# A change to a kernel

A Trainium2 kernel in Tile. Each change is traced through the code before it is run; then its result is given, and at the end why.

## The inputs

From the reference program:

~~~python
D_MODEL = 2048
BATCH = 1
SEQ = 256
DEPTH = 1
D_SSM = 1024
SSM_GROUP = 16
N_SSM_GROUPS = D_SSM // SSM_GROUP
SSM_STATE = 64
DT_MIN = 1e-3
DT_MAX = 1e-1
N_HEADS = 8
HEAD_DIM = 128
D_ATT = N_HEADS * HEAD_DIM
Q_BLOCK = 128
N_BRANCHES = 2
D_IN_PROJ = D_SSM + 3 * D_ATT + N_BRANCHES * D_MODEL
N_EXPERT_GROUPS = 4
EXPERTS_PER_GROUP = 8
N_EXPERTS = N_EXPERT_GROUPS * EXPERTS_PER_GROUP
TOP_K_IN_GROUP = 2
D_FF_EXPERT = 512
EPS = 1e-6
kernel_name = "hybrid_s5_stickbreaking_hmoe_block"
~~~

The reference program's inputs, by name, type and shape:

~~~text
x: float32 [1, 256, 2048]
attn_norm_g: float32 [1, 2048]
w_in: float32 [1, 2048, 8192]
lambda_re: float32 [1, 64, 64]
lambda_im: float32 [1, 64, 64]
log_dt: float32 [1, 64]
ssm_b_re: float32 [1, 64, 64, 16]
ssm_b_im: float32 [1, 64, 64, 16]
ssm_c_re: float32 [1, 64, 16, 64]
ssm_c_im: float32 [1, 64, 16, 64]
ssm_d: float32 [1, 1024]
w_glu: float32 [1, 1024, 1024]
q_norm_g: float32 [1, 128]
k_norm_g: float32 [1, 128]
w_branch_ssm: float32 [1, 1024, 2048]
w_branch_att: float32 [1, 1024, 2048]
w_out: float32 [1, 2048, 2048]
ffn_norm_g: float32 [1, 2048]
router_group_w: float32 [1, 2048, 4]
router_group_b: float32 [1, 4]
router_expert_w: float32 [1, 2048, 32]
router_expert_b: float32 [1, 32]
expert_w_gate: float32 [1, 32, 2048, 512]
expert_w_up: float32 [1, 32, 2048, 512]
expert_w_down: float32 [1, 32, 512, 2048]
~~~

## The kernel

This version passes the check below.

~~~python
import math
from contextlib import ExitStack
import concourse.bass as bass
import concourse.tile as tile
from concourse import mybir
from concourse._compat import with_exitstack
from concourse.masks import make_identity
F32 = mybir.dt.float32
F32R = mybir.dt.float32r
I32 = mybir.dt.int32
AF = mybir.ActivationFunctionType
OP = mybir.AluOpType
AX = mybir.AxisListType
PSUM = bass.MemoryType.PSUM
P = 128
T = 256
D = 2048
EPS = 1e-6
NE = 32
CAP = 32
BIG = 1.0e4
NEG = -1.0e30
MAGIC = 12582912.0
class Meter:
    def __init__(self, eng, load, key):
        self.eng, self.load, self.key = eng, load, key
    def __getattr__(self, name):
        f = getattr(self.eng, name)
        def call(out, *args, **kw):
            n = 1
            for d in out.shape[1:]:
                n *= d
            if self.key == "vec":
                fast = name in ("tensor_scalar", "tensor_copy")
                size = n
                if name == "tensor_reduce":
                    size = 1
                    for d in args[0].shape[1:]:
                        size *= d
                t = 0.065 + size * (0.00055 if fast else 0.00105)
            elif self.key == "act":
                t = 0.1 + n * 0.00085
            elif name == "transpose":
                t = 0.11
            elif args[1].dtype == F32R:
                t = max(n, 256) / 2400.0
            else:
                t = 4 * n / 2400.0 * (out.shape[0] / 128.0)
                if out.shape[0] == P and n <= 256:
                    t += 0.107
            self.load[self.key] += t
            return f(out, *args, **kw)
        return call
@with_exitstack
def hybrid_block(ctx, tc, A, out):
    nc = tc.nc
    load = {"vec": 0.0, "act": 0.0, "pe": 0.0}
    vec = Meter(nc.vector, load, "vec")
    act = Meter(nc.scalar, load, "act")
    pe = Meter(nc.tensor, load, "pe")
    sp, pool = nc.sync, nc.gpsimd
    U = [ctx.enter_context(tc.tile_pool(name=f"u{i}", bufs=1)) for i in range(10)]
    def unit(i, shape, dt, name):
        return U[i].tile(shape, dt, name=name, tag="u")
    def slot(h, shape, dt, name):
        return U[6].tile(shape, dt, name=name, tag=f"h{h}")
    cp = ctx.enter_context(tc.tile_pool(name="cp", bufs=1))
    wctx = ExitStack()
    wp = wctx.enter_context(tc.tile_pool(name="wp", bufs=3))
    pacc = ctx.enter_context(tc.tile_pool(name="pacc", bufs=4, space=PSUM))
    pbg = ctx.enter_context(tc.tile_pool(name="pbg", bufs=2, space=PSUM))
    ctx.enter_context(tc.manual_schedule())
    def acc_tile(name="acc"):
        return pacc.tile([P, 512], F32, name=name, tag="acc")
    def bg_tile(k):
        return pbg.tile([P, 512], F32, name="bg" + "ab"[k], tag="bg" + "ab"[k])
    blocks = []
    def add_block(src, nk, begin, mm, fin):
        blocks.append((src, nk, begin, mm, fin))
    subs = []
    raw_t, hl_t = {}, {}
    def dma(i):
        if i >= len(subs):
            return
        src, s = subs[i][:2]
        raw_t[i] = wp.tile([P, 2, 512], F32, name="raw", tag="raw")
        sp.dma_start(raw_t[i], src[:, 2 * s:2 * s + 2, :])
    def split(i):
        if i >= len(subs):
            return
        raw = raw_t.pop(i)
        h = wp.tile([P, 2, 512], F32R, name="wh", tag="wh")
        l = wp.tile([P, 2, 512], F32R, name="wl", tag="wl")
        act.copy(h, raw)
        vec.tensor_tensor(l, raw, h, op=OP.subtract)
        hl_t[i] = (h, l)
    xh = unit(0, [P, 16, T], F32R, "xh")
    xl = unit(1, [P, 16, T], F32R, "xl")
    xT = unit(4, [P, 16, T], F32, "xT")
    g1 = cp.tile([P, 16], F32, name="g1")
    small = cp.tile([P, 3, 32], F32, name="lamdt")
    dsk = cp.tile([P, 8], F32, name="dsk")
    qkg = cp.tile([P, 2], F32, name="qkg")
    g2 = cp.tile([P, 16], F32, name="g2")
    wrg = cp.tile([P, 16, 36], F32, name="wrg")
    rbias = cp.tile([P, 36], F32, name="rbias")
    ident = cp.tile([P, P], F32, name="ident")
    make_identity(nc, ident)
    ones = cp.tile([P, P], F32, name="ones")
    pool.memset(ones, 1.0)
    uge = cp.tile([P, P], F32, name="uge")
    pool.affine_select(out=uge, in_=ones, pattern=[[-1, P]], compare_op=OP.is_ge, fill=0.0,
                       base=0, channel_multiplier=1)
    ult = cp.tile([P, P], F32, name="ult")
    pool.affine_select(out=ult, in_=ones, pattern=[[1, P]], compare_op=OP.is_gt, fill=0.0,
                       base=0, channel_multiplier=-1)
    nmask = cp.tile([P, P], F32, name="nmask")
    pool.memset(nmask, 0.0)
    pool.affine_select(out=nmask, in_=nmask, pattern=[[1, P]], compare_op=OP.is_gt, fill=NEG,
                       base=0, channel_multiplier=-1)
    iota = cp.tile([P, 32], F32, name="iota")
    pool.iota(iota, pattern=[[1, 32]], base=0, channel_multiplier=0, allow_small_or_imprecise_dtypes=True)
    iotan = cp.tile([P, 32], F32, name="iotan")
    vec.tensor_scalar(iotan, iota, -BIG, None, op0=OP.add)
    desc = cp.tile([P, 8], F32, name="desc")
    vec.tensor_scalar(desc, iota[:, 0:8], -1.0, 8.0, op0=OP.mult, op1=OP.add)
    def rsqrt(y, v, t):
        act.activation(t, v, AF.Sqrt)
        vec.reciprocal(y, t)
        vec.tensor_tensor(t, y, y, op=OP.mult)
        vec.tensor_tensor(t, t, v, op=OP.mult)
        vec.tensor_scalar(t, t, -0.5, 1.5, op0=OP.mult, op1=OP.add)
        vec.tensor_tensor(y, y, t, op=OP.mult)
    rstd = cp.tile([P, 2], F32, name="rstd")
    rstdB = cp.tile([P, T], F32, name="rstdB")
    uy = unit(2, [P, 2, 8, T], F32, "uy")
    uT, yT = uy[:, 0], uy[:, 1]
    prog = {"step": 0}
    def b_orient(src, nk, lh, ll, fin, flag=None):
        st = {}
        def begin():
            if flag:
                need(flag)
            st["a"] = [acc_tile() for _ in range(2)]
        def mm(s, h, l):
            for kk in range(2):
                k = 2 * s + kk
                for t in range(2):
                    a = st["a"][t]
                    tt = slice(t * P, t * P + P)
                    pe.matmul(a, lh(k)[:, tt], h[:, kk], start=(k == 0), stop=False)
                    pe.matmul(a, lh(k)[:, tt], l[:, kk], start=False, stop=False)
                    pe.matmul(a, ll(k)[:, tt], h[:, kk], start=False, stop=(k == nk - 1))
        add_block(src, nk, begin, mm, lambda: fin(st["a"]))
    def a_orient(src, nk, rh, rl, fin, banks, flag=None):
        st = {}
        def begin():
            if flag:
                need(flag)
            st["a"] = banks()
        def mm(s, h, l):
            for kk in range(2):
                k = 2 * s + kk
                for m in range(4):
                    a = st["a"][m][:, 0:T]
                    mc = slice(m * P, m * P + P)
                    pe.matmul(a, h[:, kk, mc], rh(k), start=(k == 0), stop=False)
                    pe.matmul(a, h[:, kk, mc], rl(k), start=False, stop=False)
                    pe.matmul(a, l[:, kk, mc], rh(k), start=False, stop=(k == nk - 1))
        add_block(src, nk, begin, mm, lambda: fin(st["a"]))
    acc4 = lambda: [acc_tile() for _ in range(4)]
    bg4 = lambda: [bg_tile(0), bg_tile(0), bg_tile(1), bg_tile(1)]
    def u_fin(n):
        def f(a):
            for m in range(4):
                vec.tensor_tensor(uT[:, 4 * n + m, :], a[m][:, 0:T], rstdB, op=OP.mult)
            if n == 1:
                prog["u"] = True
        return f
    for n in range(2):
        a_orient(A["win"][n], 16, lambda k: xh[:, k], lambda k: xl[:, k], u_fin(n), bg4 if n == 0 else acc4)
    S = {}
    def qkv_fin(which, half):
        def f(a):
            if which == 0 and half == 0:
                S["vq"] = unit(9, [P, 4, 1024], F32, "vq")
                S["qk"] = unit(3, [P, 2, 2, 1024], F32, "qk")
            if which == 2 and half == 0:
                S["v"] = S["vq"][:, 0:2]
            for t in range(2):
                dst = (S["v"][:, t] if which == 2 else S["qk"][:, which, t])[:, 512 * half:512 * half + 512]
                act.activation(dst, a[t], AF.Copy, scale=rstd[:, t:t + 1])
            prog[("qkv", which, half)] = True
        return f
    for which in range(3):
        for half in range(2):
            b_orient(A["win"][2 + 2 * which + half], 16, lambda k: xh[:, k], lambda k: xl[:, k], qkv_fin(which, half))
    def gate_fin(which, n):
        def f(a):
            if n == 0:
                need("qkT" if which == 1 else "att")
                S["gate", which] = unit(3 if which == 1 else 4, [P, 2, D], F32, f"gate{which}")
            for t in range(2):
                act.activation(S["gate", which][:, t, 512 * n:512 * n + 512], a[t], AF.Sigmoid,
                               scale=rstd[:, t:t + 1])
        return f
    for n in range(4):
        b_orient(A["win"][12 + n], 16, lambda k: xh[:, k], lambda k: xl[:, k], gate_fin(1, n))
    YA = {}
    def att_fin(n):
        def f(a):
            c = slice(512 * n, 512 * n + 512)
            for t in range(2):
                g = S["gate", 1][:, t, c]
                vec.tensor_tensor(g, a[t], g, op=OP.mult)
        return f
    for n in range(4):
        b_orient(A["wba"][n], 8, lambda k: YA[k][0], lambda k: YA[k][1], att_fin(n), "att")
    for n in range(4):
        b_orient(A["win"][8 + n], 16, lambda k: xh[:, k], lambda k: xl[:, k], gate_fin(0, n))
    def glu_fin(n):
        def f(a):
            if n == 0:
                ys = unit(7, [P, 2, 8, T], F32R, "ys")
                S["ys"] = (ys[:, 0], ys[:, 1])
            for m in range(4):
                b = 4 * n + m
                act.activation(uT[:, b], a[m][:, 0:T], AF.Sigmoid)
                vec.tensor_tensor(uT[:, b], uT[:, b], yT[:, b], op=OP.mult)
                act.copy(S["ys"][0][:, b], uT[:, b])
                vec.tensor_tensor(S["ys"][1][:, b], uT[:, b], S["ys"][0][:, b], op=OP.subtract)
        return f
    for n in range(2):
        a_orient(A["wglu"][n], 8, lambda k: S["z"][0][:, k], lambda k: S["z"][1][:, k], glu_fin(n), acc4, "z")
    def ssm_fin(n):
        def f(a):
            c = slice(512 * n, 512 * n + 512)
            if n == 0:
                S["mh"] = unit(0, [P, 16, T], F32R, "mh")
                S["ml"] = unit(1, [P, 16, T], F32R, "ml")
            for t in range(2):
                g = S["gate", 0][:, t, c]
                m = S["gate", 1][:, t, c]
                vec.tensor_tensor(g, a[t], g, op=OP.mult)
                vec.tensor_tensor(m, m, g, op=OP.add)
            for t in range(2):
                later(1, lambda t=t: merge_tr(n, t))
        return f
    def merge_tr(n, t):
        ps = bg_tile(t)
        for i in range(4):
            k = 4 * n + i
            pe.transpose(ps[:, P * i:P * i + P], S["gate", 1][:, t, P * k:P * k + P], ident)
        tt = slice(P * t, P * t + P)
        pv = ps.rearrange("p (i c) -> p i c", i=4)
        act.copy(S["mh"][:, 4 * n:4 * n + 4, tt], pv)
        vec.tensor_tensor(S["ml"][:, 4 * n:4 * n + 4, tt], pv, S["mh"][:, 4 * n:4 * n + 4, tt], op=OP.subtract)
    for n in range(4):
        b_orient(A["wbs"][n], 8, lambda k: S["ys"][0][:, k], lambda k: S["ys"][1][:, k], ssm_fin(n))
    ssq = cp.tile([P, 2, 4], F32, name="ssq")
    def out_fin(n):
        def f(a):
            c = slice(512 * n, 512 * n + 512)
            x2 = S["x2"]
            if n == 0:
                xt2 = unit(2, [P, 4, 4, T], F32, "xt2")
                S["xt2"] = [xt2[:, i] for i in range(4)]
                S["lg"] = [bg_tile(1), bg_tile(1)]
            for t in range(2):
                vec.tensor_tensor(x2[:, t, c], x2[:, t, c], a[t], op=OP.add)
            for t in range(2):
                later(1, lambda t=t: x2_tr(n, t))
            for t in range(2):
                later(2, lambda t=t: route_mm(n, t))
        return f
    def x2_tr(n, t):
        ps = bg_tile(0)
        for i in range(4):
            k = 4 * n + i
            pe.transpose(ps[:, P * i:P * i + P], S["x2"][:, t, P * k:P * k + P], ident)
        act.copy(S["xt2"][n][:, :, P * t:P * t + P], ps.rearrange("p (i c) -> p i c", i=4))
        junk = slot(n, [P, 512], F32, "junk")
        act.activation(junk, S["x2"][:, t, 512 * n:512 * n + 512], AF.Square, accum_out=ssq[:, t, n:n + 1])
    def route_mm(n, t):
        for i in range(4):
            k = 4 * n + i
            pe.matmul(S["lg"][t][:, 0:36], S["xt2"][n][:, i, P * t:P * t + P], wrg[:, k], start=(k == 0), stop=(k == 15))
    for n in range(4):
        b_orient(A["wout"][n], 16, lambda k: S["mh"][:, k], lambda k: S["ml"][:, k], out_fin(n))
    for bi, (src, nk, begin, mm, fin) in enumerate(blocks):
        for s in range(nk // 2):
            subs.append((src, s, nk, begin, mm, fin))
    def x_prep(c):
        ks = slice(4 * c, 4 * c + 4)
        for k in range(4 * c, 4 * c + 4):
            vec.tensor_scalar(xT[:, k], xT[:, k], g1[:, k:k + 1], None, op0=OP.mult)
        act.copy(xh[:, ks], xT[:, ks])
        vec.tensor_tensor(xl[:, ks], xT[:, ks], xh[:, ks], op=OP.subtract)
    sp.dma_start(g1, A["g1"])
    sp.dma_start(xT[:, 0:4], A["xT"][:, 0:4])
    dma(0)
    dma(1)
    for c in range(1, 4):
        sp.dma_start(xT[:, 4 * c:4 * c + 4], A["xT"][:, 4 * c:4 * c + 4])
        if c == 1:
            dma(2)
    x_prep(0)
    split(0)
    dma(3)
    split(1)
    dma(4)
    BC = unit(8, [P, 8, 32, 16], F32, "BC")
    xtok = unit(3, [P, 2, D], F32, "xtok")
    def side_loads():
        pool.dma_start(BC[:, 0:4], A["bc"])
        pool.dma_start(dsk, A["ssm_d"])
        pool.dma_start(qkg, A["qkg"])
        pool.dma_start(g2, A["g2"])
        pool.dma_start(wrg, A["wr"])
        pool.dma_start(rbias, A["rb"])
        prog["side"] = True
    rtmp = cp.tile([P, 3, 2], F32, name="rtmp")
    def init_stats():
        pool.dma_start(small, A["lamdt"])
        pool.dma_start(xtok[:, 0], A["x"][0])
        yield 0
        yield 0
        pool.dma_start(xtok[:, 1], A["x"][1])
        yield 0
        yield 0
        side_loads()
        yield 0
        for t in range(2):
            act.activation(xtok[:, t], xtok[:, t], AF.Square, accum_out=rtmp[:, 0, t:t + 1])
        vec.tensor_scalar(rtmp[:, 1], rtmp[:, 0], 1.0 / D, EPS, op0=OP.mult, op1=OP.add)
        rsqrt(rstd, rtmp[:, 1], rtmp[:, 2])
        yield 2.0
        ps = acc_tile()
        for t in range(2):
            pe.transpose(ps[:, P * t:P * t + P], rstd[:, t:t + 1].to_broadcast([P, P]), ident)
        vec.tensor_copy(rstdB, ps[:, 0:T])
        prog["rsb"] = True
        yield 0.5
        vec.tensor_tensor(wrg, wrg, g2[:, :, None].to_broadcast([P, 16, 36]), op=OP.mult)
        vec.tensor_scalar(qkg[:, 0:1], qkg[:, 0:1], float(P) ** -0.5, None, op0=OP.mult)
        yield 0.8
    coef = [cp.tile([P, 2, 2, 16], F32, name=f"coef{h}") for h in range(2)]
    prod = [cp.tile([P, 2, 2, 16], F32, name=f"prod{h}") for h in range(2)]
    def scan(Vs):
        at = [1, 1]
        while ("V", 0) not in prog:
            yield 0
        yield -1
        while min(at) < P:
            on = [h for h in range(2) if ("V", h) in prog and at[h] < P]
            for h in on:
                X, c = Vs[h], at[h]
                vec.tensor_tensor(prod[h], X[:, c - 1][:, :, None, :].to_broadcast([P, 2, 2, 16]), coef[h], op=OP.mult)
            for k in range(2):
                for h in on:
                    X, c = Vs[h], at[h]
                    vec.tensor_tensor(X[:, c], X[:, c], prod[h][:, k], op=OP.add)
            for h in on:
                at[h] += 1
            yield 1 if on else 0
        prog["scan"] = True
    def ssm():
        sm = unit(7, [P, 40, 32], F32, "sm")
        smi = cp.tile([P, 32], I32, name="smi")
        cnt = [0]
        def new():
            cnt[0] += 1
            return sm[:, cnt[0] - 1]
        def tt(o, a, b, op):
            vec.tensor_tensor(o, a, b, op=op)
            return o
        def mul(a, b, o=None):
            return tt(new() if o is None else o, a, b, OP.mult)
        def dexp(x):
            xc, n, r, p = new(), new(), new(), new()
            vec.tensor_scalar(xc, x, -87.0, 88.0, op0=OP.max, op1=OP.min)
            vec.tensor_scalar(n, xc, 1.0 / math.log(2.0), MAGIC, op0=OP.mult, op1=OP.add)
            vec.tensor_scalar(n, n, -MAGIC, None, op0=OP.add)
            vec.scalar_tensor_tensor(r, n, -0.693359375, xc, op0=OP.mult, op1=OP.add)
            vec.scalar_tensor_tensor(r, n, 2.12194440e-4, r, op0=OP.mult, op1=OP.add)
            vec.tensor_scalar(p, r, 1.0 / 5040, None, op0=OP.mult)
            for c in (1.0 / 720, 1.0 / 120, 1.0 / 24, 1.0 / 6, 0.5, 1.0):
                vec.scalar_tensor_tensor(p, p, c, r, op0=OP.add, op1=OP.mult)
            vec.tensor_scalar(p, p, 1.0, None, op0=OP.add)
            vec.tensor_scalar(n, n, 127.0, 8388608.0, op0=OP.add, op1=OP.mult)
            vec.tensor_copy(smi, n)
            return mul(p, smi.bitcast(F32))
        lr, li, ldt = small[:, 0], small[:, 1], small[:, 2]
        dt = dexp(ldt)
        yield 2.5
        mag = dexp(mul(lr, dt))
        yield 2.5
        th, n, r, sn, sh = mul(li, dt), new(), new(), new(), new()
        vec.tensor_scalar(n, th, 1.0 / (2 * math.pi), MAGIC, op0=OP.mult, op1=OP.add)
        vec.tensor_scalar(n, n, -MAGIC, None, op0=OP.add)
        vec.scalar_tensor_tensor(r, n, -6.28125, th, op0=OP.mult, op1=OP.add)
        vec.scalar_tensor_tensor(r, n, -(2 * math.pi - 6.28125), r, op0=OP.mult, op1=OP.add)
        vec.tensor_scalar(r, r, 3.1415925, -3.1415925, op0=OP.min, op1=OP.max)
        act.activation(sn, r, AF.Sin)
        act.activation(sh, r, AF.Sin, scale=0.5)
        cs = mul(sh, sh)
        vec.tensor_scalar(cs, cs, -2.0, 1.0, op0=OP.mult, op1=OP.add)
        ar, ai = mul(mag, cs), mul(mag, sn)
        yield 2.5
        den, t = mul(lr, lr), mul(li, li)
        tt(den, den, t, OP.add)
        vec.reciprocal(den, den)
        nr = new()
        vec.tensor_scalar(nr, ar, -1.0, None, op0=OP.add)
        cr, ci, t2 = mul(nr, lr), mul(ai, lr), new()
        tt(cr, cr, mul(ai, li, t), OP.add)
        tt(ci, ci, mul(nr, li, t2), OP.subtract)
        mul(cr, den, cr)
        mul(ci, den, ci)
        a2r, a2i = mul(ar, ar), mul(ar, ai)
        tt(a2r, a2r, mul(ai, ai, t), OP.subtract)
        vec.tensor_scalar(a2i, a2i, 2.0, None, op0=OP.mult)
        for h in range(2):
            hs = slice(16 * h, 16 * h + 16)
            vec.tensor_copy(coef[h][:, 0, 0], a2r[:, hs])
            vec.tensor_copy(coef[h][:, 0, 1], a2i[:, hs])
            vec.tensor_scalar(coef[h][:, 1, 0], a2i[:, hs], -1.0, None, op0=OP.mult)
            vec.tensor_copy(coef[h][:, 1, 1], a2r[:, hs])
        yield 3.5
        def bc(a):
            return a[:, :, None].to_broadcast([P, 32, 16])
        bre, bim, t1, t2 = (BC[:, 4 + i] for i in range(4))
        BBD = unit(9, [P, 4, 32, 32], F32, "BBD")
        CBD = unit(5, [P, 4, 32, 32], F32, "CBD")
        pool.memset(BBD.rearrange("p a b c -> p (a b c)"), 0.0)
        pool.memset(CBD.rearrange("p a b c -> p (a b c)"), 0.0)
        def diag(X, s, g):
            return X[64 * g:64 * g + 64, s, :, 16 * g:16 * g + 16]
        def part(a, g):
            return a[64 * g:64 * g + 64]
        while "side" not in prog:
            yield 0
        Br, Bi, Cr, Ci = (BC[:, i] for i in range(4))
        tt(t1, Br, bc(cr), OP.mult)
        tt(t2, Bi, bc(ci), OP.mult)
        tt(bre, t1, t2, OP.subtract)
        yield 1.8
        tt(t1, Bi, bc(cr), OP.mult)
        tt(t2, Br, bc(ci), OP.mult)
        tt(bim, t1, t2, OP.add)
        for g in range(2):
            act.copy(diag(BBD, 0, g), part(bre, g))
            act.copy(diag(BBD, 1, g), part(bim, g))
        yield 1.8
        for (s, x0, x1, op) in ((2, bre, bim, OP.subtract), (3, bim, bre, OP.add)):
            tt(t1, x0, bc(ar), OP.mult)
            tt(t2, x1, bc(ai), OP.mult)
            for g in range(2):
                tt(diag(BBD, s, g), part(t1, g), part(t2, g), op)
            yield 2.4
        for g in range(2):
            act.copy(diag(CBD, 0, g), part(Cr, g))
            act.mul(diag(CBD, 1, g), part(Ci, g), -1.0)
        tt(t1, Cr, bc(ar), OP.mult)
        tt(t2, Ci, bc(ai), OP.mult)
        for g in range(2):
            tt(diag(CBD, 2, g), part(t1, g), part(t2, g), OP.subtract)
        yield 2.4
        tt(t1, Cr, bc(ai), OP.mult)
        tt(t2, Ci, bc(ar), OP.mult)
        for g in range(2):
            vec.scalar_tensor_tensor(diag(CBD, 3, g), part(t1, g), -1.0, part(t2, g), op0=OP.mult, op1=OP.subtract)
        yield 2.4
        yield 0
        BT = unit(4, [P, 8, 4, P], F32, "BT")
        for b in range(8):
            ps = bg_tile(1)
            for s in range(4):
                pe.transpose(ps[:, P * s:P * s + P], BBD[:, s, 4 * b:4 * b + 4, :].rearrange("p a c -> p (a c)"), ident)
            act.copy(BT[:, b], ps.rearrange("p (s c) -> p s c", s=4))
            yield 0.7
        CB = cp.tile([P, 8, 32], F32, name="CB")
        ps = bg_tile(1)
        for b in range(8):
            for j in range(4):
                for s in range(2):
                    pe.matmul(ps[32 * j:32 * j + 32, 32 * b:32 * b + 32], BBD[:, s, 4 * b + j], CBD[:, s, 4 * b + j],
                              start=(s == 0), stop=(s == 1), tile_position=(0, 32 * j))
            if b % 4 == 3:
                yield 1.0
        act.copy(CB, ps[:, 0:T].rearrange("p (b c) -> p b c", b=8))
        while "u" not in prog:
            yield 0
        yield 0
        Vs = [unit(7 + h, [P, P, 2, 16], F32, f"Vs{h}") for h in range(2)]
        gens.insert(1, scan(Vs))
        for b in range(8):
            tiles = [bg_tile(0), bg_tile(0), bg_tile(1), bg_tile(1)]
            for ri in range(2):
                for (s, par) in ((2 + ri, 0), (ri, 1)):
                    for j in range(4):
                        js = slice(32 * j, 32 * j + 32)
                        pe.matmul(tiles[j][:, P * ri:P * ri + P], BT[js, b, s], uT[js, b, par::2],
                                  start=(par == 0), stop=(par == 1), tile_position=(32 * j, 0))
            for j in range(4):
                src = tiles[j][:, 0:T].rearrange("p (r c) -> p c r", r=2)
                dst = Vs[b // 4][:, :, :, 4 * (b % 4) + j]
                act.copy(dst, src)
            if b % 4 == 3:
                prog["V", b // 4] = True
            yield 0
        while "scan" not in prog:
            yield 0
        yield 0
        for b in range(8):
            ps = bg_tile(0)
            X = Vs[b // 4]
            for par in (1, 0):
                for si in range(3 if par == 0 else 2):
                    for j in range(4):
                        js = slice(32 * j, 32 * j + 32)
                        i = 4 * (b % 4) + j
                        if par == 1:
                            pe.matmul(ps[js, P:2 * P], CBD[:, si, 4 * b + j], X[:, :, si, i],
                                      start=(si == 0), stop=(si == 1), tile_position=(0, 32 * j))
                        elif si == 0:
                            pe.matmul(ps[js, 0:P], CB[js, b], uT[js, b, 0::2], start=True, stop=False,
                                      tile_position=(32 * j, 32 * j))
                        else:
                            pe.matmul(ps[js, 1:P], CBD[:, 1 + si, 4 * b + j], X[:, 0:P - 1, si - 1, i],
                                      start=False, stop=(si == 2), tile_position=(0, 32 * j))
            pt = lambda a: a.rearrange("p (c t) -> p t c", t=2)
            vec.scalar_tensor_tensor(pt(yT[:, b]), pt(uT[:, b]), dsk[:, b:b + 1],
                                     ps[:, 0:T].rearrange("p (t c) -> p t c", t=2), op0=OP.mult, op1=OP.add)
            yield 0.4
        prog["y"] = True
        zz = unit(5, [P, 2, 8, T], F32R, "zz")
        S["z"] = (zz[:, 0], zz[:, 1])
        c0 = math.sqrt(2.0 / math.pi) * 0.044715
        for b in range(0, 8, 2):
            y, w = yT[:, b:b + 2], uT[:, b:b + 2]
            act.activation(w, y, AF.Square)
            vec.scalar_tensor_tensor(w, w, 1.0 / 0.044715, y, op0=OP.add, op1=OP.mult)
            act.activation(w, w, AF.Tanh, scale=c0)
            vec.tensor_scalar(y, y, 0.5, None, op0=OP.mult)
            vec.scalar_tensor_tensor(y, w, 1.0, y, op0=OP.add, op1=OP.mult)
            act.copy(S["z"][0][:, b:b + 2], y)
            vec.tensor_tensor(S["z"][1][:, b:b + 2], y, S["z"][0][:, b:b + 2], op=OP.subtract)
            yield 2.0
        prog["z"] = True
    hst = cp.tile([P, 3, 2, 2, 8], F32, name="hst")
    def attention():
        while ("qkv", 1, 1) not in prog:
            yield 0
        yield 0
        qk = S["qk"]
        for a in range(2):
            for t in range(2):
                sq = S["vq"][:, 2 + t].rearrange("p (h d) -> p h d", h=8)
                act.activation(S["vq"][:, 2 + t], qk[:, a, t], AF.Square)
                vec.tensor_reduce(hst[:, 0, a, t], sq, axis=AX.X, op=OP.add)
                yield 1.1
        vec.tensor_scalar(hst[:, 0], hst[:, 0], 1.0 / P, EPS, op0=OP.mult, op1=OP.add)
        rsqrt(hst[:, 1], hst[:, 0], hst[:, 2])
        yield 1.5
        yield 0
        for a in range(2):
            for t in range(2):
                q3 = qk[:, a, t].rearrange("p (h d) -> p h d", h=8)
                vec.tensor_tensor(q3, q3, hst[:, 1, a, t][:, :, None].to_broadcast([P, 8, P]), op=OP.mult)
                yield 1.1
        yield 0
        QT = [slot(h, [P, 2, T], F32, f"qkT{h}") for h in range(8)]
        for h in range(8):
            ps = bg_tile(1)
            for a in range(2):
                for t in range(2):
                    pe.transpose(ps[:, T * a + P * t:T * a + P * t + P], qk[:, a, t, P * h:P * h + P], ident)
            for a in range(2):
                act.activation(QT[h][:, a], ps[:, T * a:T * a + T], AF.Copy, scale=qkg[:, a:a + 1])
            yield 0.6
        prog["qkT"] = True
        AT = unit(4, [P, 2, 2, 2, 3, P], F32, "AT")
        gens.insert(0, heads(QT, AT[:, 0], (0, 2)))
        gens.insert(1, heads(QT, AT[:, 1], (4, 6)))
    def heads(QT, at, firsts):
        while ("qkv", 2, 1) not in prog:
            yield 0
        if firsts[0]:
            yield -3
        v = S["v"]
        z, e = at[:, 0], at[:, 1]
        zf, ef = (a.rearrange("p i a b -> p i (a b)") for a in (z, e))
        for h0 in firsts:
            for i in range(2):
                h = h0 + i
                ps = bg_tile(1)
                pe.matmul(ps[:, 0:T], QT[h][:, 1, 0:P], QT[h][:, 0], start=True, stop=True)
                pe.matmul(ps[:, T:T + P], QT[h][:, 1, P:T], QT[h][:, 0, P:T], start=True, stop=True)
                act.copy(zf[:, i, P:T], ps[:, P:T])
                vec.tensor_tensor(z[:, i, 0:3:2], ps[:, 0:384].rearrange("p (a b) -> p a b", a=3)[:, 0:3:2],
                                  nmask[:, None, :].to_broadcast([P, 2, P]), op=OP.add)
                yield 0
            act.activation(ef, zf, AF.Abs)
            act.activation(ef, ef, AF.Exp, scale=-1.0)
            act.activation(ef, ef, AF.Ln, bias=1.0)
            yield -2
            vec.scalar_tensor_tensor(ef, zf, 0.0, ef, op0=OP.max, op1=OP.add)
            yield 0
            for i in range(2):
                ps = bg_tile(0)
                pe.matmul(ps[:, 0:T], uge, ef[:, i, 0:T], start=True, stop=False)
                pe.matmul(ps[:, P:T], ones, ef[:, i, T:384], start=False, stop=True)
                pe.matmul(ps[:, T:384], uge, ef[:, i, T:384], start=True, stop=True)
                vec.tensor_tensor(zf[:, i], zf[:, i], ps[:, 0:384], op=OP.subtract)
                yield 0
            act.activation(ef, zf, AF.Exp)
            yield -2
            ps = bg_tile(1)
            for i in range(2):
                vs = slice(P * (h0 + i), P * (h0 + i) + P)
                pe.matmul(ps[:, T * i:T * i + T], v[:, 0, vs], ef[:, i, 0:T], start=True, stop=False)
                pe.matmul(ps[:, T * i + P:T * i + T], v[:, 1, vs], ef[:, i, T:384], start=False, stop=True)
            for i in range(2):
                y = slot(h0 + i, [P, 2, T], F32R, f"ya{h0 + i}")
                act.copy(y[:, 0], ps[:, T * i:T * i + T])
                vec.tensor_tensor(y[:, 1], ps[:, T * i:T * i + T], y[:, 0], op=OP.subtract)
                YA[h0 + i] = (y[:, 0], y[:, 1])
            yield 0
        if len(YA) == 8:
            prog["att"] = True
    ring = [U[i] for i in (8, 5, 7, 4, 3, 1)]
    pieces = [(e, i) for e in range(NE) for i in range(6)]
    ptile = {}
    nextp = [0]
    def load_piece():
        n = nextp[0]
        if n >= len(pieces):
            return
        e, i = pieces[n]
        tl = ring[n % len(ring)].tile([P, 4, 1024], F32, name="ew", tag="u")
        if i < 4:
            sp.dma_start(tl, A["wgu"][e][:, 4 * i:4 * i + 4, :])
        else:
            sp.dma_start(tl, A["wd"][e][:, 4 * (i - 4):4 * (i - 4) + 4, :])
        ptile[e, i] = tl
        nextp[0] += 1
    gens = [init_stats(), attention(), ssm()]
    pend = []
    def later(d, f):
        pend.append((prog["step"] + d, f))
    def run_pend():
        k = 0
        while k < len(pend):
            if pend[k][0] <= prog["step"]:
                pend.pop(k)[1]()
            else:
                k += 1
    def need(flag):
        while flag not in prog:
            assert gens
            for g in list(gens):
                if next(g, None) is None:
                    gens.remove(g)
    SLACK = 2.0
    rest = {}
    load["vec"] = load["act"] = load["pe"] = 0.0
    nsub = len(subs)
    first_out = nsub - 32
    for i in range(nsub):
        prog["step"] = i
        src, s, nk, begin, mm, fin = subs[i]
        if i == 7:
            need("rsb")
        if i in (1, 3, 5):
            x_prep((i + 1) // 2)
        split(i + 2)
        dma(i + 5)
        if s == 0:
            begin()
        h, l = hl_t.pop(i)
        mm(s, h, l)
        run_pend()
        if s == nk // 2 - 1:
            fin()
        for g in list(gens):
            while rest.get(g, 0) <= i:
                if load["vec"] > load["pe"] + SLACK or load["act"] > load["pe"] + SLACK:
                    break
                c = next(g, None)
                if c is None:
                    gens.remove(g)
                    break
                if c <= 0:
                    rest[g] = i + 1 - c
        load["vec"] = max(load["vec"], load["pe"] - SLACK)
        load["act"] = max(load["act"], load["pe"] - SLACK)
        if i == first_out - 24:
            S["x2"] = unit(9, [P, 2, D], F32, "x2")
            for t in range(2):
                sp.dma_start(S["x2"][:, t], A["x"][t])
        if i >= first_out + 2 and i % 5 == 0 and nextp[0] < 5:
            load_piece()
    while pend:
        prog["step"] += 1
        run_pend()
    x2 = S["x2"]
    wctx.close()
    rt = ctx.enter_context(tc.tile_pool(name="rt", bufs=1, reuse_waits="tile"))
    w2 = ctx.enter_context(tc.tile_pool(name="w2", bufs=1, reuse_waits="tile"))
    ring.append(w2)
    r2 = cp.tile([P, 4, 2], F32, name="r2")
    vec.tensor_reduce(r2[:, 0], ssq, axis=AX.X, op=OP.add)
    vec.tensor_scalar(r2[:, 1], r2[:, 0], 1.0 / D, EPS, op0=OP.mult, op1=OP.add)
    rsqrt(r2[:, 2], r2[:, 1], r2[:, 3])
    rs2 = r2[:, 2]
    lg = rt.tile([P, 2, 36], F32, name="lgs")
    for t in range(2):
        vec.scalar_tensor_tensor(lg[:, t], S["lg"][t][:, 0:36], rs2[:, t:t + 1], rbias, op0=OP.mult, op1=OP.add)
    R1 = rt.tile([P, 12, 2], F32, name="R1")
    R4 = rt.tile([P, 3, 2, 4], F32, name="R4")
    R8 = rt.tile([P, 6, 2, 8], F32, name="R8")
    R32 = rt.tile([P, 5, 2, 4, 8], F32, name="R32")
    def bcl(a, n):
        return a[:, :, None].to_broadcast([P, 2, n])
    def first_max(oh, x, m, tmp, one, n):
        vec.tensor_reduce(m, x, axis=AX.X, op=OP.max)
        vec.tensor_tensor(tmp, x, bcl(m, n), op=OP.is_equal)
        vec.tensor_tensor(tmp, tmp, desc[:, None, 8 - n:8].to_broadcast([P, 2, n]), op=OP.mult)
        vec.tensor_reduce(one, tmp, axis=AX.X, op=OP.max)
        vec.tensor_tensor(oh, tmp, bcl(one, n), op=OP.is_equal)
    gl = lg[:, :, 0:4]
    oh_g = R4[:, 0]
    first_max(oh_g, gl, R1[:, 0], R4[:, 1], R1[:, 1], 4)
    vec.tensor_tensor(R4[:, 2], gl, bcl(R1[:, 0], 4), op=OP.subtract)
    act.activation(R4[:, 2], R4[:, 2], AF.Exp)
    el4 = lg[:, :, 4:36].rearrange("p t (g e) -> p t g e", g=4)
    ohb = oh_g[:, :, :, None].to_broadcast([P, 2, 4, 8])
    vec.tensor_tensor(R32[:, 0], el4, ohb, op=OP.mult)
    el = R8[:, 0]
    vec.tensor_reduce(el, R32[:, 0].rearrange("p t g e -> p t e g"), axis=AX.X, op=OP.add)
    oh1, oh2 = R8[:, 1], R8[:, 2]
    first_max(oh1, el, R1[:, 2], R8[:, 3], R1[:, 3], 8)
    vec.scalar_tensor_tensor(el, oh1, NEG, el, op0=OP.mult, op1=OP.add)
    first_max(oh2, el, R1[:, 4], R8[:, 3], R1[:, 5], 8)
    vec.tensor_tensor(R8[:, 4], oh1, oh2, op=OP.add)
    vec.tensor_tensor(R32[:, 1], ohb, R8[:, 4][:, :, None, :].to_broadcast([P, 2, 4, 8]), op=OP.mult)
    vec.tensor_tensor(R1[:, 6], R1[:, 4], R1[:, 2], op=OP.subtract)
    act.activation(R1[:, 6], R1[:, 6], AF.Exp)
    M = R32[:, 1].rearrange("p t g e -> p t (g e)")
    rk = bg_tile(1)
    pe.matmul(rk[:, 0:32], ult, M[:, 0], start=True, stop=True)
    pe.matmul(rk[:, 32:64], ult, M[:, 1], start=True, stop=False)
    pe.matmul(rk[:, 32:64], ones, M[:, 0], start=False, stop=True)
    pe.matmul(rk[:, 64:96], ones, M[:, 0], start=True, stop=False)
    pe.matmul(rk[:, 64:96], ones, M[:, 1], start=False, stop=True)
    vec.tensor_reduce(R1[:, 7], R4[:, 2], axis=AX.X, op=OP.add)
    vec.tensor_reduce(R1[:, 8], R4[:, 2], axis=AX.X, op=OP.max)
    vec.tensor_scalar(R1[:, 9], R1[:, 6], 1.0, None, op0=OP.add)
    vec.tensor_tensor(R1[:, 9], R1[:, 9], R1[:, 7], op=OP.mult)
    vec.reciprocal(R1[:, 9], R1[:, 9])
    vec.tensor_tensor(R1[:, 9], R1[:, 9], R1[:, 8], op=OP.mult)
    vec.tensor_tensor(R1[:, 10], R1[:, 9], R1[:, 6], op=OP.mult)
    vec.tensor_tensor(oh1, oh1, bcl(R1[:, 9], 8), op=OP.mult)
    vec.tensor_tensor(oh2, oh2, bcl(R1[:, 10], 8), op=OP.mult)
    vec.tensor_tensor(R8[:, 5], oh1, oh2, op=OP.add)
    vec.tensor_tensor(R32[:, 2], ohb, R8[:, 5][:, :, None, :].to_broadcast([P, 2, 4, 8]), op=OP.mult)
    G = R32[:, 2].rearrange("p t g e -> p t (g e)")
    rank = rk[:, 0:64].rearrange("p (t e) -> p t e", t=2)
    slotv = R32[:, 3].rearrange("p t g e -> p t (g e)")
    vec.scalar_tensor_tensor(slotv, M, -BIG, rank, op0=OP.mult, op1=OP.add)
    Go = R32[:, 4].rearrange("p t g e -> p t (g e)")
    vec.scalar_tensor_tensor(Go, rank, float(CAP), G, op0=OP.is_ge, op1=OP.mult)
    OV = rt.tile([P, 3, 32], F32, name="OV")
    vec.tensor_scalar(OV[:, 0], rk[:, 64:96], float(CAP), None, op0=OP.is_gt)
    vec.tensor_copy(OV[:, 1], OV[:, 0])
    sh = 1
    while sh < 32:
        vec.tensor_copy(OV[:, 2], OV[:, 1])
        vec.tensor_tensor(OV[:, 1, sh:], OV[:, 2, sh:], OV[:, 2, :32 - sh], op=OP.add)
        sh *= 2
    ovn = rt.tile([P, 1], F32, name="ovn")
    vec.tensor_copy(ovn, OV[:, 1, 31:32])
    vec.tensor_tensor(OV[:, 1], OV[:, 1], OV[:, 0], op=OP.mult)
    OL = rt.tile([1, 32, 32], F32, name="OL")
    one_row = lambda a: a[0:1, None, :].to_broadcast([1, 32, 32])
    io1 = rt.tile([1, 32], F32, name="io1")
    vec.tensor_scalar(io1, iota[0:1], 1.0, None, op0=OP.add)
    vec.tensor_tensor(OL, one_row(OV[:, 1]), io1[:, :, None].to_broadcast([1, 32, 32]), op=OP.is_equal)
    vec.tensor_tensor(OL, OL, one_row(iota), op=OP.mult)
    olf = rt.tile([1, 33], F32, name="olf")
    vec.tensor_reduce(olf[:, 1:33], OL, axis=AX.X, op=OP.add)
    vec.tensor_copy(olf[:, 0:1], ovn[0:1])
    oli = rt.tile([1, 33], I32, name="oli")
    vec.tensor_copy(oli, olf)
    accv = unit(0, [P, 2, D], F32, "accv")
    XB = unit(2, [P, 2, 16, P], F32, "XB")
    XE = [None, None]
    SC = [None, None]
    def gather(q):
        EQ = slot(0, [P, 2, 4, 32], F32, "EQ")
        SL = slot(1, [P, 2, P], F32, "SL")
        es = slice(4 * q, 4 * q + 4)
        vec.tensor_tensor(EQ, slotv[:, :, es][:, :, :, None].to_broadcast([P, 2, 4, 32]),
                          iotan[:, None, None, :].to_broadcast([P, 2, 4, 32]), op=OP.is_equal)
        EQf = EQ.rearrange("p t e c -> p t (e c)")
        for t in range(2):
            vec.tensor_scalar(SL[:, t], EQf[:, t], rs2[:, t:t + 1], None, op0=OP.mult)
        vec.tensor_tensor(EQ, EQ, G[:, :, es][:, :, :, None].to_broadcast([P, 2, 4, 32]), op=OP.mult)
        X = XB[:, q % 2]
        for k4 in range(4):
            ps = bg_tile(0)
            for i in range(4):
                k = 4 * k4 + i
                for t in range(2):
                    pe.matmul(ps[:, P * i:P * i + P], x2[:, t, P * k:P * k + P], SL[:, t], start=(t == 0), stop=(t == 1))
            vec.tensor_tensor(X[:, 4 * k4:4 * k4 + 4], ps.rearrange("p (i c) -> p i c", i=4),
                              g2[:, 4 * k4:4 * k4 + 4, None].to_broadcast([P, 4, P]), op=OP.mult)
        ps = bg_tile(1)
        for t in range(2):
            pe.transpose(ps[:, P * t:P * t + P], EQf[:, t], ident)
        sc = slot(2 + q % 2, [P, T], F32, "sc")
        act.copy(sc, ps[:, 0:T])
        XE[q % 2], SC[q % 2] = X, sc
    Y4 = [None]
    def expert(e):
        q, i = divmod(e, 4)
        X = XE[q % 2]
        gu = acc_tile()
        for k in range(16):
            w = ptile[e, k // 4]
            for j in range(4):
                pe.matmul(gu[32 * j:32 * j + 32, 0:T], X[:, k, 32 * i:32 * i + 32], w[:, k % 4, T * j:T * j + T],
                          start=(k == 0), stop=(k == 15), tile_position=(0, 32 * j))
            if k % 4 == 3:
                load_piece()
        sg = slot(4 + e % 2, [P, P], F32, "sg")
        act.activation(sg, gu[:, 0:P], AF.Silu)
        vec.tensor_tensor(sg, sg, gu[:, P:T], op=OP.mult)
        ht = bg_tile(1)
        pe.transpose(ht[:, 0:P], sg, ident)
        hT = slot(6 + e % 2, [P, P], F32, "hT")
        act.copy(hT, ht[:, 0:P])
        dn = acc_tile()
        for j in range(4):
            w = ptile[e, 4 + j // 2].rearrange("p a b -> p (a b)").rearrange("p (j c) -> p j c", j=2)
            for c in range(4):
                pe.matmul(dn[32 * c:32 * c + 32, :], hT[:, 32 * j:32 * j + 32], w[:, j % 2, 512 * c:512 * c + 512],
                          start=(j == 0), stop=(j == 3), tile_position=(0, 32 * c))
            if j % 2 == 1:
                load_piece()
        if i == 0:
            Y4[0] = rt.tile([P, D], F32, name="Y4")
        for c in range(4):
            dst, srcp = Y4[0][32 * i:32 * i + 32, 512 * c:512 * c + 512], dn[32 * c:32 * c + 32, :]
            if c % 2:
                vec.tensor_copy(dst, srcp)
            else:
                act.copy(dst, srcp)
    def scatter(q):
        for t in range(2):
            for n in range(4):
                ps = acc_tile()
                pe.matmul(ps, SC[q % 2][:, P * t:P * t + P], Y4[0][:, 512 * n:512 * n + 512], start=True, stop=True)
                c = slice(512 * n, 512 * n + 512)
                vec.tensor_tensor(accv[:, t, c], (x2 if q == 0 else accv)[:, t, c], ps, op=OP.add)
    while nextp[0] < len(ring):
        load_piece()
    gather(0)
    for e in range(NE):
        expert(e)
        if e % 4 == 2 and e < NE - 4:
            gather(e // 4 + 1)
        if e % 4 == 3:
            scatter(e // 4)
    XO = unit(3, [P, 16, T], F32, "XO")
    WO = [unit(u, [P, 4, 1024], F32, f"WO{u}") for u in (4, 5, 7, 2)]
    hO = unit(8, [P, 2, 512], F32, "hO")
    hOT = unit(1, [P, 4, T], F32, "hOT")
    novr = nc.values_load(oli[0:1, 0:1], min_val=0, max_val=15)
    with tc.For_i(0, novr) as it:
        er = nc.values_load(oli[0:1, bass.ds(it + 1, 1)], min_val=0, max_val=NE - 1)
        gp = [acc_tile() for _ in range(4)]
        for k4 in range(4):
            sp.dma_start(WO[k4], A["wgu"][bass.ds(er, 1), :, 4 * k4:4 * k4 + 4, :].rearrange("a p k c -> p (a k) c"))
            for t in range(2):
                ps = bg_tile(0)
                for i in range(4):
                    k = 4 * k4 + i
                    pe.transpose(ps[:, P * i:P * i + P], x2[:, t, P * k:P * k + P], ident)
                vec.tensor_tensor(XO[:, 4 * k4:4 * k4 + 4, P * t:P * t + P], ps.rearrange("p (i c) -> p i c", i=4),
                                  g2[:, 4 * k4:4 * k4 + 4, None].to_broadcast([P, 4, P]), op=OP.mult)
            for i in range(4):
                k = 4 * k4 + i
                for t in range(2):
                    for hf in range(2):
                        pe.matmul(gp[2 * t + hf], XO[:, k, P * t:P * t + P], WO[k4][:, i, 512 * hf:512 * hf + 512],
                                  start=(k == 0), stop=(k == 15))
        for t in range(2):
            for hf in range(2):
                g4 = gp[2 * t + hf].rearrange("p (j s c) -> p j s c", j=2, s=2)
                h4 = hO[:, t, T * hf:T * hf + T].rearrange("p (j c) -> p j c", j=2)
                act.activation(h4, g4[:, :, 0], AF.Silu, scale=rs2[:, t:t + 1])
                vec.scalar_tensor_tensor(h4, g4[:, :, 1], rs2[:, t:t + 1], h4, op0=OP.mult, op1=OP.mult)
            ps = bg_tile(1)
            for j in range(4):
                pe.transpose(ps[:, P * j:P * j + P], hO[:, t, P * j:P * j + P], ident)
            vec.tensor_copy(hOT[:, :, P * t:P * t + P], ps.rearrange("p (j c) -> p j c", j=4))
        for j2 in range(2):
            sp.dma_start(WO[j2], A["wd"][bass.ds(er, 1), :, 4 * j2:4 * j2 + 4, :].rearrange("a p k c -> p (a k) c"))
        for t in range(2):
            for n in range(4):
                ps = acc_tile()
                for j in range(4):
                    w = WO[j // 2].rearrange("p a b -> p (a b)").rearrange("p (j c) -> p j c", j=2)
                    pe.matmul(ps, hOT[:, j, P * t:P * t + P], w[:, j % 2, 512 * n:512 * n + 512],
                              start=(j == 0), stop=(j == 3))
                c = slice(512 * n, 512 * n + 512)
                vec.scalar_tensor_tensor(accv[:, t, c], ps, Go[:, t, bass.ds(er, 1)], accv[:, t, c],
                                         op0=OP.mult, op1=OP.add)
    for t in range(2):
        sp.dma_start(out[t], accv[:, t])
def _layout(inputs):
    import numpy as np
    g = {k: np.asarray(v) for k, v in inputs.items()}
    c = np.ascontiguousarray
    def tiles(w):
        k, n = w.shape
        return c(w.reshape(k // P, P, n // 512, 512).transpose(2, 1, 0, 3))
    def pair(a):
        return a.reshape(32, 2, 64, -1).transpose(1, 2, 0, 3).reshape(P, 32, -1)
    x = g["x"].reshape(T, D)
    out = {
        "x": c(x.reshape(2, P, D)),
        "xT": c(x.T.reshape(16, P, T).transpose(1, 0, 2)),
        "g1": c(g["attn_norm_g"].reshape(16, P).T),
        "win": tiles(g["w_in"][0]),
        "lamdt": c(np.stack([pair(g["lambda_re"][0])[..., 0], pair(g["lambda_im"][0])[..., 0],
                             pair(np.repeat(g["log_dt"][0][:, None], 64, 1))[..., 0]], 1)),
        "bc": c(np.stack([pair(g["ssm_b_re"][0]), pair(g["ssm_b_im"][0]),
                          pair(g["ssm_c_re"][0].transpose(0, 2, 1)), pair(g["ssm_c_im"][0].transpose(0, 2, 1))], 1)),
        "ssm_d": c(g["ssm_d"].reshape(8, P).T),
        "qkg": c(np.stack([g["q_norm_g"][0], g["k_norm_g"][0]], 1)),
        "wglu": tiles(g["w_glu"][0]),
        "wbs": tiles(g["w_branch_ssm"][0]),
        "wba": tiles(g["w_branch_att"][0]),
        "wout": tiles(g["w_out"][0]),
        "g2": c(g["ffn_norm_g"].reshape(16, P).T),
        "wr": c(np.concatenate([g["router_group_w"][0], g["router_expert_w"][0]], 1).reshape(16, P, 36).transpose(1, 0, 2)),
        "rb": c(np.broadcast_to(np.concatenate([g["router_group_b"][0], g["router_expert_b"][0]])[None], (P, 36))),
        "wgu": c(np.stack([g["expert_w_gate"][0].reshape(NE, 16, P, 4, P), g["expert_w_up"][0].reshape(NE, 16, P, 4, P)], 4)
                 .transpose(0, 2, 1, 3, 4, 5).reshape(NE, P, 16, 1024)),
        "wd": c(g["expert_w_down"][0].reshape(NE, 4, P, D).transpose(0, 2, 1, 3).reshape(NE, P, 8, 1024)),
    }
    return out
def kernel(**inputs):
    import concourse.bacc as _bacc
    import concourse.tile as _tile
    from concourse.bass_utils import run_bass_kernel_spmd as _run
    arrays = _layout(inputs)
    nc = _bacc.Bacc("TRN2", target_bir_lowering=False, num_devices=1)
    aps = {n: nc.dram_tensor(n, a.shape, mybir.dt.from_np(a.dtype), kind="ExternalInput").ap() for n, a in arrays.items()}
    out = nc.dram_tensor("out", (2, P, D), F32, kind="ExternalOutput").ap()
    with _tile.TileContext(nc) as tc:
        hybrid_block(tc, aps, out)
    r = _run(nc, [arrays], core_ids=[0])
    return r.results[0]["out"].reshape(1, T, D)
~~~

## The check

Each version is built for the chip and then run in the instruction-level simulator with its race detector on. The run must end, and the outputs must be finite and agree with the reference within bounds. A version can fail by a data race, a semaphore race, a deadlock, NaN or inf, wrong values, a read of memory that it has not written, or a refusal by the build. The simulator fills memory that was never written with NaN and refuses most reads of bytes that still belong to an earlier tile. Tile gives a tile its slot at its first write; tiles of one tag take their slots in the order in which the code first writes them, while other ready work may be reordered; a deadlock over slots is found when the kernel is built. The race detector takes semaphore waits and drains, with what follows from them, as order. Queue order serves between TensorE's matmuls and transposes, except in the row-tile case below; on another engine it does not order a compute instruction's write after an earlier compute instruction's read, whatever the distance. It also counts as data races, when nothing orders them, two engines on one PSUM bank and 32-partition quadrant, reads included; two matmuls from different row tiles of one tiling mode into one bank and quadrant; and two Pool instructions in which different Q7 cores both read or both write the same 16 partitions, the cores being counted from each operand's start partition. A wait on an engine's compute instruction covers its earlier compute instructions. Most reads of SBUF or PSUM bytes last written under another tensor's name are refused, padding included.

## Change 1, to the kernel above

~~~diff
--- before.py
+++ after.py
@@ -362,6 +362,8 @@
                     vec.tensor_tensor(X[:, c], X[:, c], prod[h][:, k], op=OP.add)
             for h in on:
                 at[h] += 1
+            if len(on) == 1:
+                load["vec"] += 0.4
             yield 1 if on else 0
         prog["scan"] = True
     def ssm():
~~~

### Trace

1. The diff has one hunk. In `scan`, after `at[h] += 1`, `if len(on) == 1: load["vec"] += 0.4`. It touches a Python counter only: no instruction, operand, bank, tag or shape is added. The counter decides when generators emit.

2. Readers of the counter: the main loop breaks out of a generator if `load["vec"] > load["pe"] + SLACK`, and afterwards raises `vec` to at least `pe - SLACK`. Emission order can therefore move, and `manual_schedule()` takes the order from the code. The question is which unit tile depends on the scan's pace.

3. Scan trip cost: `prod` has 64 elements, 0.065+0.0672=0.132. Two adds of 32 cost 0.0986 each. A lone trip was 0.329 and becomes 0.729; a trip with both halves stays at 0.659.

4. List order: `gens.insert(1, scan(Vs))` with `[attention, ssm]` gives `[attention, scan, ssm]`. `u` is set at i=15 (two blocks of 8 steps). The V loop emits one b per step after a `yield 0`: b=0..3 at 16..19 at the earliest. Scan sees `("V",0)` at 20, and `yield -1` rests it until 22. `ssm` emits b=4 at 20 and b=5 at 21.

5. At 22 scan runs first. Its `yield 1` keeps it in the while loop until vec exceeds pe+2. `ssm` then tests the same condition and breaks. b=6 and b=7 are not emitted, so `("V",1)` stays unset. The same holds on each later step: `ssm` is starved until `at[0]` reaches 128 and scan yields 0.

6. Length of that starvation: a b_orient step has 12 matmuls of 512/2400, or 2.56 on pe. `split` costs 0.065+1.075=1.14 on vec, leaving 1.42. Before the change, 127 x 0.329 = 41.8; less the 4.0 burst, that is about 27 steps, ending near 49 from the earliest start, with some delay if attention overlaps. After it, 127 x 0.729 = 92.6, less 4.0, is about 62 steps. The end is near 84 at the earliest, later with attention's own vec work.

7. What b=6 and b=7 read: `BT[js, b, s]`, where `BT = unit(4, ...)`. Next tile in unit 4: `AT = unit(4, [P, 2, 2, 2, 3, P], ...)`, first written by `act.copy(zf[:, i, P:T], ...)` in `heads`. Does AT now come first?

8. Attention starts after `("qkv",1,1)` at i=47 and is ahead of scan in the list. At each step's start vec has gained 1.14 against pe's 2.56, so even a counter left at pe+2.73 drops below the threshold and attention advances. Four squares with reductions (1.14 each), the rsqrt and four multiplies take about fourteen steps. Eight QT rounds cost act 0.64 each and no vec. qkT is therefore set around 60 to 67. `heads` also waits for `("qkv",2,1)` at i=63. AT is first written around 64 to 68.

9. Can `need` rescue b=6 and b=7? It calls `next` on every generator, ignoring load. `need("qkT")` runs at the gate fin, i=71, when qkT is already set, so it does nothing. `need("att")` runs at i=96. Both are after AT's first write in any case.

10. Other unit handoffs: BBD to vq in unit 9 at i=23 happens after `ssm` has finished CB, before scan matters; closed. Vs0 and Vs1 in units 7 and 8 are allocated together before scan. zz follows the last CBD read inside `ssm` itself. `need("z")` at i=144 forces the rest, so no late reader of `z` appears.

11. Consequence in unit 4 (bufs=1): AT's first write needs BT's slot, which is released after all BT accessors, including the b=6,7 matmuls emitted about twenty steps later. Those are behind the AT-dependent work: ACT's copy into AT stands before later ACT splits, whose `wh` tiles feed PE matmuls queued ahead of the BT reads. `manual_schedule()` makes each engine issue its instructions in the order written, so neither queue can pass the block. The cycle is ACT copy, BT release, later PE matmul, earlier PE matmul, later ACT split.

12. Could it instead be a read of foreign bytes? That would need the slot to be handed over before BT's release; the release waits for all accessors, so the cycle comes first. The forecast is a slot deadlock over unit 4 at build. The uncertainty is the approximate step count, with a margin of roughly fifteen steps.

Verdict before the run: it deadlocks (chance of passing: 10 in 100).

### Result

The version deadlocked.

~~~text
DeadlockException: Deadlock detected!
Tile AT_2071 (needed by I-2260, InstTensorCopy from kernel.py::52) is waiting for a slot of tag 'u' of pool 'u4' (bufs=1); all of that tag's slots are held by BT_909.
Tile raw_2272 (needed by I-2273, InstDMACopy from kernel.py::87) is waiting for a slot of tag 'raw' (without tag= or offset=, a tile's tag is its name) of pool 'wp' (bufs=3); all of that tag's slots are held by raw_2193, raw_2217, raw_2241.
If the tiles on a line above must be live at the same time, raise bufs= for their tag or give some of them another tag.
  line 966, in kernel: with _tile.TileContext(nc) as tc:
~~~

## Trying a fix

Step 11 found this cycle, which rests on the starvation of step 5. AT_2071, needed by I-2260, is AT, and BT_909 is BT, holding pool `u4` for b=6 and b=7. The three held raw tiles and waiting raw_2272 are the weight stream stalled behind it. `ssm` must precede `scan`.

~~~diff
--- before.py
+++ after.py
@@ -496,5 +496,5 @@
         yield 0
         Vs = [unit(7 + h, [P, P, 2, 16], F32, f"Vs{h}") for h in range(2)]
-        gens.insert(1, scan(Vs))
+        gens.append(scan(Vs))
         for b in range(8):
             tiles = [bg_tile(0), bg_tile(0), bg_tile(1), bg_tile(1)]
~~~

With `scan` last, `ssm` meets each step's load before scan spends it: at most 2.73 + 1.14 - 2.56 = 1.31 above pe. V blocks 6 and 7 are emitted at steps 22 and 23 at the earliest, long before AT. About 16 lone trips keep the 0.4 charge, adding 6.4, or five steps. Scan should end in the eighties or, with attention's work, later; `need("z")` at 144 still drains it. The moved order could expose another handoff. Chance of passing: 88 in 100.

The patched version passed the check.

The pass bears out that emitting V blocks 6 and 7 early closes the fault for the check; it does not prove the step counts, and the patched version was not run on a chip. `scan` gives up its place before `ssm`, and BT still precedes AT by pace; a flag waited on before the `AT = unit(4, ...)` line would also serve. "About 16 lone trips" is far too low, because each V block also adds 16 matmuls of 0.32, or 5.1, to `pe`. From the counter's floor, with `scan` running behind `ssm`, its first two steps of trips take 15 and 9 lone trips. The second half makes up the same 24 at the end, so about 48 lone trips add 19.2, or some fourteen steps, not five.

## Why change 1 failed

In the manual schedule a tile of a `bufs=1` tag can be written only after every reader of the tile that holds the slot, so none of those readers may stand behind that write, in a queue or through a chain of waits. The rule comes from the slot release, which waits for all accessors. Before the change no line tied AT to BT: only the cheaper lone scan trips let `ssm` finish in time.

On a chip. The build stops while the instructions are being ordered, so no program exists and nothing reaches a chip.

The trace in hindsight. Steps 5, 7 and 11 decided it and hold. In step 10, "BBD to vq in unit 9 at i=23" names the step of the `unit(9, ...)` call. The slot changes hands at the first write of vq, the Square in `attention`, at i=48 at the earliest, so the conclusion for unit 9 holds. In step 8 "about fourteen steps" is false: four reductions and four multiplies at 1.14 and an rsqrt of about 0.6 make some 9.7 on vec, or seven steps at 1.42, eight to nine with the rests. The eight QT rounds fit in about one step, since act is far below its limit, so qkT is set near 57, not 60 to 67. `heads` then waits for `("qkv", 2, 1)` and can write AT in step 63 itself, since `fin` runs before the generators. In step 6 "the 4.0 burst" is short: the floor of pe - 2 is applied at the end of a step, and the next step's 1.42 widens the room to 5.4, which moves the end by one step. None of this changes the forecast. The patched version relies on the same pacing: with `scan` last, `ssm` meets the load test first and emits b=6 and b=7 some 35 steps before AT.

To carry over. When a change alters a counter that paces Python generators, check every `bufs=1` tile handed from one generator to another: no reader of the old tile may stand behind the new tile's first write, and emitting all of them before that write makes sure of it. A flag secures that order; pace, or a place in the generator list, gives it only by a margin that has to be counted again after each change.
